# A change to a kernel

A Trainium2 kernel in Tile. Each change is traced through the code before it is run; then its result is given, and at the end why.

## The inputs

From the reference program:

~~~python
D_MODEL = 1024
BATCH = 1
SEQ = 1024
DEPTH = 2
N_EVEN = (DEPTH + 1) // 2
N_ODD = DEPTH // 2
ALPHA = (2.0 * DEPTH) ** 0.25
BETA = (8.0 * DEPTH) ** -0.25
LN_EPS = 1e-5
CONV_DIM = D_MODEL // 2
CONV_WIDTH = 31
SGU_DIM = D_MODEL // 2
SGU_GROUPS = 4
SGU_GROUP_DIM = SGU_DIM // SGU_GROUPS
CHUNK = 128
AB_IN = 2 * CONV_DIM + 2 * SGU_DIM
AB_MIX = CONV_DIM + SGU_DIM
RWKV_HEAD = 64
RWKV_HEADS = D_MODEL // RWKV_HEAD
DECAY_LORA = 64
AAA_LORA = 64
GATE_LORA = 128
GN_EPS = 64e-5
FFN_HIDDEN = -(-8 * D_MODEL // (3 * 256)) * 256
kernel_name = 'hybrid_conv_sgu_rwkv7_deepnorm'
~~~

The reference program's inputs, by name, type and shape:

~~~text
x: float32 [1, 1024, 1024]
ab_w_in: float32 [1, 1024, 2048]
ab_b_in: float32 [1, 2048]
conv_w: float32 [1, 31, 1, 512]
conv_b: float32 [1, 512]
conv_norm_g: float32 [1, 512]
conv_norm_b: float32 [1, 512]
sgu_norm_g: float32 [1, 512]
sgu_norm_b: float32 [1, 512]
sgu_w: float32 [1, 4, 128, 128]
sgu_b: float32 [1, 4, 128]
ab_w_out: float32 [1, 1024, 1024]
ab_b_out: float32 [1, 1024]
rwkv_mu: float32 [1, 6, 1024]
rwkv_w_rkv: float32 [1, 3, 1024, 1024]
rwkv_w0: float32 [1, 1024]
rwkv_w_w1: float32 [1, 1024, 64]
rwkv_w_w2: float32 [1, 64, 1024]
rwkv_a0: float32 [1, 1024]
rwkv_a_w1: float32 [1, 1024, 64]
rwkv_a_w2: float32 [1, 64, 1024]
rwkv_g_w1: float32 [1, 1024, 128]
rwkv_g_w2: float32 [1, 128, 1024]
rwkv_k_k: float32 [1, 1024]
rwkv_k_a: float32 [1, 1024]
rwkv_r_k: float32 [1, 16, 64]
rwkv_ln_g: float32 [1, 1024]
rwkv_ln_b: float32 [1, 1024]
rwkv_w_out: float32 [1, 1024, 1024]
ffn_w_in: float32 [2, 1024, 5632]
ffn_w_out: float32 [2, 2816, 1024]
ln_mix_g: float32 [2, 1024]
ln_mix_b: float32 [2, 1024]
ln_ffn_g: float32 [2, 1024]
ln_ffn_b: float32 [2, 1024]
~~~

## The kernel

This version passes the check below. Parts that the changes do not touch are left out, as marked.

~~~python
from contextlib import ExitStack
import itertools
import math
import concourse.bass as bass
import concourse.tile as tile
from concourse import mybir
from concourse.masks import make_identity
F32 = mybir.dt.float32
F32R = mybir.dt.float32r
F16 = mybir.dt.float16
U8 = mybir.dt.uint8
U32 = mybir.dt.uint32
AF = mybir.ActivationFunctionType
ALU = mybir.AluOpType
PSUM = bass.MemoryType.PSUM
DRAM = bass.MemoryType.DRAM
P = 128
D = 1024
T = 1024
KT = 8
TH = 512
HID = 2816
NHT = HID // P
TAPS = 31
ALPHA = 4.0 ** 0.25
LN_EPS = 1e-5
GN_EPS = 64e-5
CDEC = math.exp(-0.5)
NH = 16
COLS = [("b_in", 12), ("conv_w", 4 * TAPS), ("conv_b", 4), ("cn_g", 4), ("cn_b", 4),
        ("mu", 48), ("w0", 8), ("a0", 8), ("k_k", 8), ("k_a", 8), ("r_k", 8),
        ("mix0_g", 8), ("mix0_b", 8), ("ffn0_g", 8), ("ffn0_b", 8), ("mix1_g", 8), ("mix1_b", 8)]
COFF = {}
_o = 0
for _n, _c in COLS:
    COFF[_n] = _o
    _o += _c
NCOLS = _o
ROWS = ["ab_b_out", "mix0_g", "mix0_b", "ffn0_g", "ffn0_b", "mix1_g", "mix1_b", "ffn1_g", "ffn1_b",
        "rln_g", "rln_b"]
HROWS = ["b_v", "sn_g", "sn_b", "sgu_b"]
class Ctx:
    pass
def f(ap):
    return ap.bitcast(F32)
SLOT = 1056
N_ARENA, N_W, N_RAW, N_T = 33, 9, 4, 8
NB_A, NB_B, NB_C = 3, 3, 2
FIRST = 7
LN_A = {3: (0,), 4: (1,), 5: (2,), 6: (3,)}
JP = 4
KEEP = 6
BANKS = "bbbaaacc"
HG = 4
INV = 1
YLATE = 0
ORDER = "CIPCDIPICICCEIPDIEDPPICIPICICIPCI"
SCAN_EARLY = 32
E_EARLY, E_LOAD, E_TURN, E_PER, E_LN = 2, (175, 153, 140, 29), 33, 1, 1
CONV_DVE = ((0, 0), (1, 0), (2, 0), (3, 0), (3, 1))
CONV_POOL = ((0, 1), (1, 1), (2, 1))
CONV_B = 1
PUMP = dict(dve=5, pool=4)
def build(tc, xT, xtok, w_ab, w_abv, w_abo, cols, rows, hrows, sguw, f_in, f_out, w_r, w_k, w_v, w_o,
          l_w1, l_a1, l_g1, l_w2, l_a2, l_g2, out, dbg=None):
    nc = tc.nc
    c = Ctx()
    c.tc, c.nc = tc, nc
    c.first_loads = None
    with ExitStack() as es:
        setup(c, es, rows, hrows)
        dram = es.enter_context(tc.tile_pool(name="dram", bufs=1, space=DRAM))
        xres = dram.tile([T, D], F32, name="xres")
        scr = {n: dram.tile([8, P, 8, P], F32, name=f"scr_{n}") for n in ("R", "K", "KN", "KA", "SW")}
        scrv = dram.tile([T, D], F32, name="scr_v")
        scry = dram.tile([T, D], F32, name="scr_y")
        def show(n, tiles):
            if dbg is not None and n in dbg:
                for i, a in enumerate(tiles):
                    nc.sync.dma_start(dbg[n][i * P:(i + 1) * P, :], a)
        res = [dram.tile([T, D], F32, name=f"res{i}") for i in range(2)]
        hscr = dram.tile([NHT, P, T], F32, name="scr_h")
        xc = phase_a(c, xT, xtok, w_ab, w_abv, w_abo, sguw, cols, res[0])
        def masks():
            c.scan = scan_const(c)
        x1 = ffn(c, 0, xc, f_in, f_out, "mix0", "ffn0", res[0], hscr, fp32_out=True, spill=xres, aside=masks)
        if dbg is not None and "b" in dbg:
            nc.sync.dma_start(dbg["b"], xres)
        scan = phase_d(c, scr, scrv, scry, l_g2)
        phase_c(c, x1, scr, scrv, w_r, w_k, w_v, l_w1, l_a1, l_g1, l_w2, l_a2, scan)
        if dbg is not None and "R" in dbg:
            for n in scr:
                nc.sync.dma_start(dbg[n], scr[n])
            nc.sync.dma_start(dbg["V"], scrv)
        xc = phase_e(c, scry, xres, w_o, scan, res[1])
        if dbg is not None and "Y" in dbg:
            nc.sync.dma_start(dbg["Y"], scry)
        ffn(c, 1, xc, f_in, f_out, "mix1", "ffn1", res[1], hscr, final=out)
def setup(c, es, rows, hrows):
    nc, tc = c.nc, c.tc
    const = es.enter_context(tc.tile_pool(name="const", bufs=1))
    c.pool = es.enter_context(tc.tile_pool(name="arena", bufs=1))
    c.psum = es.enter_context(tc.tile_pool(name="psum", bufs=1, space=PSUM))
    c.const = const
    colt = const.tile([P, NCOLS], F32, name="colt")
    c.colt = colt
    c.col = lambda n, i=0: colt[:, COFF[n] + i:COFF[n] + i + 1]
    c.colr = lambda n, i, k: colt[:, COFF[n] + i:COFF[n] + i + k]
    c.row = lambda n: rows[ROWS.index(n):ROWS.index(n) + 1, :]
    c.hrow = lambda n: hrows[HROWS.index(n):HROWS.index(n) + 1, :]
    c.ident = const.tile([P, P], F32, name="ident")
    make_identity(nc, c.ident)
    c.mhalf = const.tile([P, 64], F32, name="mhalf")
    nc.vector.memset(c.mhalf, -0.5)
def big(c, name, dtype=F32, cols=1024):
    t = c.pool.tile([P, SLOT * 4 // mybir.dt.size(dtype)], dtype, name=name, tag="big", bufs=N_ARENA)
    return t[:, 0:cols]
def tmp(c, name, dtype=F32):
    return c.pool.tile([P, 512], dtype, name=name, tag="t", bufs=N_T)
def small(c, shape, name, tag, bufs=4):
    return c.pool.tile(shape, F32, name=name, tag=tag, bufs=bufs)
def bank(c, which, name, shape=None, dtype=F32):
    return c.psum.tile(shape or [P, 512], dtype, name=name, tag="ps" + which,
                       bufs=dict(a=NB_A, b=NB_B, c=NB_C)[which])
def bcast_row(c, row_ap, n, name):
    t = c.pool.tile([P, 1024], F32, name=name, tag="row", bufs=2)
    c.nc.sync.dma_start(t[:, 0:n], row_ap[:, 0:n].to_broadcast([P, n]))
    return t
def raw_load(c, src, n=1024):
    raw = c.pool.tile([P, 1024], F32, name="wraw", tag="wraw", bufs=N_RAW)
    d = c.nc.sync.dma_start(raw[:, 0:n], src)
    if c.first_loads:
        after(c, d, c.first_loads)
    return raw
def load_unit(c, src, arena=False, lo_eng=None):
    nc = c.nc
    raw = raw_load(c, src)
    if arena:
        hi, lo = big(c, "whi", F32R), big(c, "wlo", F32R)
    else:
        hi = c.pool.tile([P, 1024], F32R, name="whi", tag="w", bufs=N_W)
        lo = c.pool.tile([P, 1024], F32R, name="wlo", tag="w", bufs=N_W)
    nc.scalar.copy(hi, raw)
    (lo_eng or nc.vector).tensor_tensor(lo, raw, f(hi), op=ALU.subtract)
    return hi, lo
def split(c, hi, lo, src, on_act=True, eng=None):
    nc = c.nc
    if on_act:
        nc.scalar.copy(hi, src)
    else:
        nc.vector.tensor_copy(hi, src)
    return (eng or nc.vector).tensor_tensor(lo, src, f(hi), op=ALU.subtract)
def pace(c, ins):
    return after(c, ins, c.last_mm)
def after(c, ins, dep):
    c.tc.add_manual_dep(ins.ins, dep.ins.name, mybir.DependencyInfo(
        mybir.DependencyClass.NoSync, mybir.DependencyReason.SCHED_ONLY), reason="pace")
    return ins
def act_half(c, name):
    r = []
    for q in range(4):
        hi = big(c, f"{name}h", F32R).rearrange("p (k t) -> p k t", k=2)
        lo = big(c, f"{name}l", F32R).rearrange("p (k t) -> p k t", k=2)
        r.append((hi, lo))
    return r
def mm3(c, ps, lhs, rhs, start, stop, ls, rs):
    nc = c.nc
    (ah, al), (bh, bl) = lhs, rhs
    nc.tensor.matmul(ps, ls(ah), rs(bh), start=start, stop=False)
    nc.tensor.matmul(ps, ls(ah), rs(bl), start=False, stop=False)
    c.last_mm = nc.tensor.matmul(ps, ls(al), rs(bh), start=False, stop=stop)
def proj_T(c, ps, unit, xs, m=P):
    for k in range(KT):
        mm3(c, ps, unit, xs[k // 2], k == 0, k == KT - 1, lambda w: w[:, k * m:(k + 1) * m],
            lambda a: a[:, k % 2, 0:TH])
def proj_tok(c, ps, units, xs, t, turn=None):
    for k in range(KT):
        mm3(c, ps, xs[k // 2], units[k // 2], k == 0, k == KT - 1, lambda a: a[:, k % 2, t * P:(t + 1) * P],
            lambda w: w[:, (k % 2) * 512:(k % 2) * 512 + 512])
        if turn:
            turn(k)
def norm_stats(c, n):
    return small(c, [P, n // 512, 6], "bst", f"bst{n // 512}")
def norm(c, dst, src, n, st=None, shift=False):
    nc = c.nc
    if st is None:
        st = norm_stats(c, n)
        for i in range(n // 512):
            nc.vector.bn_stats(st[:, i, :], src[:, i * 512:(i + 1) * 512])
    mv = small(c, [P, 2], "bmv", "bmv")
    nc.vector.bn_aggr(mv, st)
    ve = small(c, [P, 1], "ve", "ve")
    nc.vector.tensor_scalar_add(ve, mv[:, 1:2], LN_EPS)
    r = small(c, [P, 1], "rstd", "rstd")
    c.last_pow = nc.gpsimd.tensor_tensor(r, ve, c.mhalf[:, 0:1], op=ALU.pow)
    if dst is None and not shift:
        return mv[:, 0:1], r
    nb = small(c, [P, 1], "nb", "nb")
    nc.vector.scalar_tensor_tensor(nb, mv[:, 0:1], -1.0, r, op0=ALU.mult, op1=ALU.mult)
    if dst is None:
        return nb, r
    nc.scalar.activation(dst, src, AF.Identity, bias=nb, scale=r)
def ln_to_T(c, acc, tt, gname, dest, norms, fp32_out=False, st=None):
    nc = c.nc
    norm(c, acc, acc, D, st)
    nc.sync.dma_start(norms[tt * P:(tt + 1) * P, :], acc)
    h, col = tt // 4, (tt % 4) * P
    if not fp32_out:
        xt = dest.x[tt] = big(c, "xt").rearrange("p (k t) -> p k t", k=KT)
    for q in range(2):
        pt = bank(c, "b", "pt", [P, 4, P])
        for j in range(4):
            nc.tensor.transpose(pt[:, j, :], acc[:, (q * 4 + j) * P:(q * 4 + j + 1) * P], c.ident)
        for j in range(4):
            k = q * 4 + j
            d = dest[h][k // 2][:, k % 2, 1 + col:1 + col + P] if fp32_out else xt[:, k, :]
            if j % 2 == 0:
                nc.vector.tensor_scalar(d, pt[:, j, :], c.col(gname + "_g", k), c.col(gname + "_b", k),
                                        op0=ALU.mult, op1=ALU.add)
            else:
                nc.scalar.activation(d, pt[:, j, :], AF.Identity, bias=c.col(gname + "_b", k),
                                     scale=c.col(gname + "_g", k))
        if not fp32_out and h == 0:
            dest.put(c, ("11", "21")[q], tt, xt[:, q * 4:q * 4 + 4, :])
class Seven:
    def __init__(self):
        self.x, self.B = [None] * 8, {}
    def put(self, c, name, t, src):
        if name not in self.B:
            self.B[name] = [tuple(big(c, "xc" + e, F32R).rearrange("p (k t) -> p k t", k=2) for e in "hl")
                            for _ in range(2)]
        s = slice(t % 4 * P, t % 4 * P + P)
        for e, (hi, lo) in enumerate(self.B[name]):
            split(c, hi[:, :, s], lo[:, :, s], src[:, 2 * e:2 * e + 2, :])
    def combine(self, c):
        sub = lambda d, a, b: c.nc.vector.tensor_tensor(d, a, b, op=ALU.subtract)
# ... lines 237 to 252 left out
def ln_gain(c, x, rows):
    c.nc.gpsimd.tensor_tensor(x, x, rows[0], op=ALU.mult)
    c.nc.gpsimd.tensor_tensor(x, x, rows[1], op=ALU.add)
def ln_rows(c, name):
    return bcast_row(c, c.row(name + "_g"), D, "g_row"), bcast_row(c, c.row(name + "_b"), D, "b_row")
def phase_a(c, xT, xtok, w_ab, w_abv, w_abo, sguw, cols, res):
    nc = c.nc
    xs, loads = [], []
    def load_x(h, qs=range(4)):
        if len(xs) <= h:
            xs.append(act_half(c, "x"))
        for q in qs:
            raw = big(c, "xraw")
            loads.append(nc.sync.dma_start(raw, xT[h, :, q * 1024:(q + 1) * 1024]))
            if len(loads) > 1:
                after(c, loads[-1], loads[-2])
            split(c, xs[h][q][0], xs[h][q][1], raw.rearrange("p (k t) -> p k t", k=2))
    yin = [None] * 4
    consts = {}
    def load_consts():
        ca, cb, cc = big(c, "ca"), big(c, "cb"), big(c, "cc")
        for d, n in ((ca[:, 0:512], "b_v"), (ca[:, 512:], "sn_g"), (cb[:, 0:512], "sn_b"), (cb[:, 512:], "sgu_b")):
            nc.sync.dma_start(d, c.hrow(n).to_broadcast([P, 512]))
            consts[n] = d
        wsT = cc[:, 0:512].rearrange("p (g t) -> p g t", g=4)
        nc.sync.dma_start(wsT, sguw)
        nc.gpsimd.affine_select(wsT, wsT, pattern=[[0, 4], [1, P]], compare_op=ALU.is_ge, fill=0.0, base=0,
                                channel_multiplier=-1)
        consts["wsT"] = wsT
    acc = [None] * 8
    queue, co = {}, []
    def pump(n=None):
        for k, g in list(queue.items()):
            for _ in range(n or PUMP[k]):
                if next(g, "end") == "end":
                    del queue[k]
                    break
    ready = set()
    done = {(j, h): False for j in range(4) for h in range(2)}
    def drain(h):
        while not all(done[j, h] for j in range(4)):
            pump(1)
    def in_proj():
        for j in range(4):
            if j == 0:
                load_x(0, [0])
                wv = load_unit(c, w_ab[0])
                wg = load_unit(c, w_ab[4])
                load_x(0, [1, 2, 3])
                nc.sync.dma_start(c.colt, cols)
                load_x(1)
                c.first_loads = loads[FIRST]
                load_consts()
            else:
                wv, wg = load_unit(c, w_ab[j]), load_unit(c, w_ab[4 + j])
            for h in range(2):
                pv = bank(c, "a", "pv")
                proj_T(c, pv, wv, xs[h])
                pump()
                pg = bank(c, "a", "pg")
                proj_T(c, pg, wg, xs[h])
                sg = tmp(c, "sg")
                nc.scalar.activation(sg, pg, AF.Sigmoid, bias=c.col("b_in", 4 + j))
                if j == h == 0:
                    co.extend([[big(c, "co").rearrange("p (k t) -> p k t", k=2) for _ in range(2)] for _ in range(2)])
                    queue.update(dve=conv_dve(), pool=conv_pool())
                if h == 0:
                    yin[j] = big(c, "yin", cols=30 + T)
                    nc.vector.memset(yin[j][:, 0:30], 0.0)
                nc.vector.scalar_tensor_tensor(yin[j][:, 30 + h * TH:30 + (h + 1) * TH], pv, c.col("b_in", j), sg,
                                               op0=ALU.add, op1=ALU.mult)
                ready.add((j, h))
                pump()
    def u_proj(j):
        wu = first_u if j == 0 else load_unit(c, w_ab[8 + j])
        for h in range(2):
            pu = bank(c, "a", "pu")
            proj_T(c, pu, wu, xs[h])
            if j == h == 0:
                v_mix(7, v)
            g = tmp(c, "ug")
            nc.scalar.activation(g, pu, AF.Gelu_apprx_tanh, bias=c.col("b_in", 8 + j))
            z = u[h][j // 2][:, j % 2, :]
            nc.vector.tensor_tensor(z, z, g, op=ALU.mult)
            pump()
        if j % 2 == 1:
            for h in range(2):
                split(c, yz[h][2 + j // 2][0], yz[h][2 + j // 2][1], u[h][j // 2])
    def v_proj(tt, units, v):
        p = bank(c, "a", "pvv")
        proj_tok(c, p, units, xs[tt // 4], tt % 4)
        v[tt] = tmp(c, "v")
        nc.vector.tensor_tensor(v[tt], p, consts["b_v"], op=ALU.add)
        nc.scalar.activation(v[tt], v[tt], AF.Gelu_apprx_tanh)
        mean, r = norm(c, None, v[tt], 512)
        nc.vector.scalar_tensor_tensor(v[tt], v[tt], mean, consts["sn_g"], op0=ALU.subtract, op1=ALU.mult)
        nc.vector.scalar_tensor_tensor(v[tt], v[tt], r, consts["sn_b"], op0=ALU.mult, op1=ALU.add)
    def v_mix(tt, v):
        h, t = tt // 4, tt % 4
        p = bank(c, "c", "psv", [P, 4, P])
        for g in range(4):
            nc.tensor.matmul(p[:, g, :], v[tt][:, g * P:(g + 1) * P], consts["wsT"][:, g, :], start=True, stop=True)
        for e in range(2):
            nc.vector.tensor_tensor(u[h][e][:, :, t * P:(t + 1) * P], p[:, 2 * e:2 * e + 2, :],
                                    consts["sgu_b"].rearrange("p (g t) -> p g t", g=4)[:, 2 * e:2 * e + 2, :],
                                    op=ALU.add)
    def taps(j, h):
        return (co[h][j // 2][:, j % 2, :], lambda i: yin[j][:, h * TH + i:h * TH + i + TH],
                lambda i: c.col("conv_w", j * TAPS + i), c.col("conv_b", j))
    def conv_dve():
        for j, h in CONV_DVE:
            while (j, h) not in ready:
                yield
            o, src, w, b = taps(j, h)
            pace(c, nc.vector.tensor_scalar(o, src(0), w(0), b, op0=ALU.mult, op1=ALU.add))
            for i in range(1, TAPS):
                yield
                pace(c, nc.vector.scalar_tensor_tensor(o, src(i), w(i), o, op0=ALU.mult, op1=ALU.add))
            done[j, h] = True
            yield
    def conv_pool():
        ring = Ring(c, "ctap", 512, 2)
        for j, h in CONV_POOL:
            while (j, h) not in ready:
                yield
            o, src, w, b = taps(j, h)
            pace(c, nc.scalar.activation(o, src(0), AF.Identity, bias=b, scale=w(0)))
            for i in range(1, TAPS):
                yield
                t_ = ring()
                pace(c, nc.scalar.activation(t_, src(i), AF.Copy, scale=w(i)))
                nc.gpsimd.tensor_tensor(o, t_, o, op=ALU.add)
            done[j, h] = True
            yield
    def conv_norm(tt):
        h, t = tt // 4, tt % 4
        pt = bank(c, "b", "ct", [P, 4, P])
        for j in range(4):
            nc.tensor.transpose(pt[:, j, :], co[h][j // 2][:, j % 2, t * P:(t + 1) * P], c.ident)
        nb, r = norm(c, None, pt.rearrange("p j t -> p (j t)"), 512, shift=True)
        for e in range(2):
            nc.scalar.activation(co[h][e][:, :, t * P:(t + 1) * P], pt[:, 2 * e:2 * e + 2, :], AF.Identity, bias=nb,
                                 scale=r)
    def conv_act(tt):
        h, t = tt // 4, tt % 4
        p2 = bank(c, "b", "ct2", [P, 4, P])
        for j in range(4):
            nc.tensor.transpose(p2[:, j, :], co[h][j // 2][:, j % 2, t * P:(t + 1) * P], c.ident)
        ys = tmp(c, "ys").rearrange("p (j t) -> p j t", j=4)
        for j in range(4):
            nc.scalar.activation(ys[:, j, :], p2[:, j, :], AF.Silu, bias=c.col("cn_b", j), scale=c.col("cn_g", j))
        for e in range(2):
            hi, lo = yz[h][e]
            split(c, hi[:, :, t * P:(t + 1) * P], lo[:, :, t * P:(t + 1) * P], ys[:, 2 * e:2 * e + 2, :])
    xc = Seven()
    def ln(tt):
        ln_to_T(c, acc[tt], tt, "mix0", xc, res)
    in_proj()
    units = [load_unit(c, w_abv[q]) for q in range(4)]
    u = [[big(c, "u").rearrange("p (k t) -> p k t", k=2) for _ in range(2)] for _ in range(2)]
    v = {}
    for tt in range(8):
        v_proj(tt, units, v)
        if tt == 7:
            first_u = load_unit(c, w_ab[8])
        pump()
        if tt > 0:
            v_mix(tt - 1, v)
    yz = [act_half(c, "yz") for _ in range(2)]
    for j in range(4):
        u_proj(j)
        if j == 0:
            drain(0)
            for t in range(4):
                conv_norm(t)
        elif j == 1:
            for t in range(4):
                conv_act(t)
    bo = [tmp(c, "bo_row") for _ in range(2)]
    for n in range(2):
        nc.sync.dma_start(bo[n], c.row("ab_b_out")[:, n * 512:(n + 1) * 512].to_broadcast([P, 512]))
    units = [load_unit(c, w_abo[q], arena=q >= 4) for q in range(8)]
    def out_proj(tt):
        h, t = tt // 4, tt % 4
        a = acc[tt] = big(c, "acc")
        raw = raw_load(c, xtok[tt * P:(tt + 1) * P, :])
        nc.scalar.activation(a, raw, AF.Copy, scale=ALPHA)
        for n in range(2):
            s = slice(n * 512, (n + 1) * 512)
            nc.gpsimd.tensor_tensor(a[:, s], a[:, s], bo[n], op=ALU.add)
        for n in range(2):
# ... lines 444 to 449 left out
    for tt in range(8):
# ... lines 451 to 461 left out
    for tt in range(4, 8):
        ln(tt)
    return xc
def ffn(c, layer, xc, f_in, f_out, before, lnname, res, hscr, fp32_out=False, final=None, spill=None, aside=None):
    nc = c.nc
    def block(src):
        t_ = c.pool.tile([P, 1024], F32R, name="wb", tag="w", bufs=N_W)
        hi, lo = t_[:, 0:512], t_[:, 512:1024]
        split(c, hi, lo, src)
        return hi, lo
    def prod(ps, w, name, start=False):
        for k in range(4):
            (ah, al), (bh, bl) = w, xc.B[name][k // 2]
            for i, (a_, b_) in enumerate(((ah, bh), (ah, bl), (al, bh))):
                c.last_mm = nc.tensor.matmul(ps, a_[:, k * P:(k + 1) * P], b_[:, k % 2, :],
                                             start=start and k == i == 0, stop=False, skip_group_check=True)
    done = {}
    def first(j, raw):
        keep_ = big(c, "p1")
        p1, sg = keep_[:, 0:512], keep_[:, 512:1024]
        px = bank(c, "a", "px")
        prod(px, block(raw[:, 0:512]), "11", True)
        nc.scalar.copy(p1, px)
        yield
        prod(px, block(raw[:, 512:1024]), "21")
        nc.scalar.activation(sg, px, AF.Silu)
        done[j] = p1, sg
        yield
    def hidden(j):
        raw, rup = raw_load(c, f_in[layer, 2 * j]), raw_load(c, f_in[layer, 2 * j + 1])
        half = None
        if j not in done:
            half = first(j, raw)
            next(half)
        a11, a12, a21, a22 = raw[:, 0:512], raw[:, 512:1024], rup[:, 0:512], rup[:, 512:1024]
        sums = [c.pool.tile([P, 1024], F32, name="sums", tag="row", bufs=2) for _ in range(2)]
        s1, s3, s2, s4 = [t_[:, e * 512:(e + 1) * 512] for t_ in sums for e in range(2)]
        nc.vector.tensor_tensor(s1, a21, a22, op=ALU.add)
        nc.vector.tensor_tensor(s2, s1, a11, op=ALU.subtract)
        nc.vector.tensor_tensor(s3, a11, a21, op=ALU.subtract)
        nc.vector.tensor_tensor(s4, a12, s2, op=ALU.subtract)
        py, pz = bank(c, "b", "py"), bank(c, "c", "pz")
        prod(py, block(s2), "t2", True)
        if half is None:
            p1 = done[j][0]
            u2 = tmp(c, "u2")
            nc.vector.tensor_tensor(u2, py, p1, op=ALU.add)
            prod(pz, block(s1), "t1", True)
            prod(py, block(s3), "t3")
        u3 = tmp(c, "u3")
        if half is not None:
            prod(pz, block(s1), "t1", True)
            next(half)
            p1 = done[j][0]
            u2 = tmp(c, "u2")
            nc.vector.tensor_tensor(u2, py, p1, op=ALU.add)
            prod(py, block(s3), "t3")
        p1, sg = done.pop(j)
        hf = big(c, "hf")
        nc.vector.tensor_tensor(u3, py, p1, op=ALU.add)
        nc.vector.tensor_tensor(u3, pz, u3, op=ALU.add)
        prod(py, block(a22), "t4")
        up = tmp(c, "up")
        nc.vector.tensor_tensor(up, py, p1, op=ALU.add)
# ... lines 526 to 529 left out
        nc.vector.tensor_tensor(hf[:, 512:1024], u3, u2, op=ALU.mult)
        nc.sync.dma_start(hscr[j], hf)
    acc, dest, kept = [None] * 8, [], {}
    def load_hidden(i):
        raw = raw_load(c, hscr[i])
        hi, lo = big(c, "hh", F32R), big(c, "hl", F32R)
        split(c, hi, lo, raw)
        return hi, lo
    def down(n):
# ... lines 539 to 541 left out
        def mm(tt, i, hs, w):
            if i == 0:
                ps[tt] = bank(c, BANKS[tt], "pd")
            mm3(c, ps[tt], hs, w, i == 0, i == NHT - 1, lambda y: y[:, tt * P:(tt + 1) * P], lambda w_: w_)
            if i == NHT - 1:
                if n == 0:
                    st[tt] = norm_stats(c, D)
                nc.vector.scalar_tensor_tensor(acc[tt][:, s], acc[tt][:, s], ALPHA, ps[tt], op0=ALU.mult, op1=ALU.add)
                nc.vector.bn_stats(st[tt][:, n, :], acc[tt][:, s])
        def load(i):
            hs = kept[i] if i in kept else load_hidden(i)
            if n == 0 and i in tail:
                kept[i] = hs
            return hs, block(raw_load(c, f_out[layer, i][:, s], 512)[:, 0:512])
        for i in range(NHT - KEEP if n else NHT):
            hs, w = load(i)
            if n == i == 0:
                for tt in range(8):
                    acc[tt] = big(c, "acc")
                    nc.sync.dma_start(acc[tt], res[tt * P:(tt + 1) * P, :])
                    ln_gain(c, acc[tt], rows_)
            for tt in range(8):
                mm(tt, i, hs, w)
        if n:
            ops = [load(i) for i in tail]
            for tt in range(8):
                for i, (hs, w) in zip(tail, ops):
                    mm(tt, i, hs, w)
                if final is not None:
                    ln_out(tt)
                elif tt > 1:
# ... lines 573 to 577 left out
    def ln_out(tt):
        a, rows_ = acc[tt], slice(tt * P, (tt + 1) * P)
        mean, r = norm(c, None, a, D, st[tt])
        if tt < 7:
            nb = small(c, [P, 1], "nb", "nb")
            nc.vector.scalar_tensor_tensor(nb, mean, -1.0, r, op0=ALU.mult, op1=ALU.mult)
        for n in range(2):
            s = slice(n * 512, (n + 1) * 512)
            if n == 0 and tt < 7:
                nc.scalar.activation(a[:, s], a[:, s], AF.Identity, bias=nb, scale=r)
                nc.gpsimd.tensor_tensor(a[:, s], a[:, s], g_row[:, s], op=ALU.mult)
                nc.gpsimd.tensor_tensor(a[:, s], a[:, s], b_row[:, s], op=ALU.add)
            else:
                nc.vector.scalar_tensor_tensor(a[:, s], a[:, s], mean, g_row[:, s], op0=ALU.subtract, op1=ALU.mult)
                nc.vector.scalar_tensor_tensor(a[:, s], a[:, s], r, b_row[:, s], op0=ALU.mult, op1=ALU.add)
            (nc.sync if n else nc.scalar).dma_start(final[rows_, s], a[:, s])
    def ln(tt):
        a = acc[tt]
        if tt % 4 == 0:
            if fp32_out:
                dest.append([big(c, "x1", cols=1056).rearrange("p (k t) -> p k t", k=2) for _ in range(4)])
                for q in range(4):
                    first = dest[-1][q][:, :, 0:1]
                    if tt == 0:
                        nc.vector.memset(first, 0.0)
                    else:
                        nc.vector.tensor_copy(first, dest[0][q][:, :, TH:TH + 1])
            else:
                dest.append(act_half(c, "xf"))
        ln_to_T(c, a, tt, lnname, dest, spill, fp32_out=fp32_out, st=st[tt])
    for j in range(JP):
        for _ in first(j, raw_load(c, f_in[layer, 2 * j])):
# ... lines 610 to 622 left out
def phase_c(c, x1, scr, scrv, w_r, w_k, w_v, l_w1, l_a1, l_g1, l_w2, l_a2, scan):
# ... lines 624 to 626 left out
    def spill(n, k, h, src):
        dst = scr[n][4 * h:4 * h + 4, :, k, :].rearrange("c p t -> p c t")
        nc.sync.dma_start(dst, src.rearrange("p (c t) -> p c t", c=4))
    c.omu = c.const.tile([P, 48], F32, name="omu")
    nc.vector.tensor_scalar(c.omu, c.colr("mu", 0, 48), -1.0, 1.0, op0=ALU.mult, op1=ALU.add)
    jobs = []
    def add(gen, steps):
        jobs.append([gen, steps])
    def step(left=1):
        n = -(-sum(j[1] for j in jobs) // (left + 1))
        for _ in range(n):
            if next(jobs[0][0], "end") == "end":
                assert jobs[0][1] == 1
            jobs[0][1] -= 1
            if not jobs[0][1]:
                jobs.pop(0)
    def flush():
        while jobs:
            step(0)
# ... lines 646 to 659 left out
    def heavy(h, i):
        r = []
        add(mix(h, i, r), KT)
        return r
    def light(h, i, src, m, func, out):
        pair = m == 64
        def steps():
            r = []
            if pair:
                u = c.pool.tile([P, 1024], F32R, name="whl", tag="w", bufs=N_W).rearrange("p (k e m) -> p k e m", k=KT, e=2)
# ... lines 670 to 674 left out
            def mm(k):
                if pair:
                    nc.tensor.matmul(p, u[:, k].rearrange("p e m -> p (e m)"), r[k // 2][0][:, k % 2, 0:TH],
                                     start=k == 0, stop=k == KT - 1, skip_group_check=True)
                    nc.tensor.matmul(p[0:m, :], u[:, k, 0, :], r[k // 2][1][:, k % 2, 0:TH],
                                     start=False, stop=k == KT - 1, skip_group_check=True)
                else:
                    mm3(c, p[0:m, :], u, r[k // 2], k == 0, k == KT - 1, lambda w: w[:, k * m:(k + 1) * m],
                        lambda a: a[:, k % 2, 0:TH])
# ... lines 684 to 702 left out
    def unit2(src):
        raw = raw_load(c, src)
        u = c.pool.tile([P, 1024], F32R, name="whl", tag="w", bufs=N_W)
        nc.scalar.copy(u, raw)
        nc.vector.tensor_tensor(u[64:], raw[64:], f(u[64:]), op=ALU.subtract)
        return u
    def lora2(u, hid, k):
        p = bank(c, "c", "pl")
        s = slice(k * P, (k + 1) * P)
        nc.tensor.matmul(p, u[:, s], hid[0], start=True, stop=False)
        c.last_mm = nc.tensor.matmul(p, u[0:64, s], hid[1], start=False, stop=True)
        return p
    def low_rank(h):
        hid = []
        for n in range(2):
            t_ = c.pool.tile([P, 1024], F32R, name="hid", tag="row", bufs=2)
            hid.append((t_[:, 0:512], t_[0:64, 512:1024]))
        light(h, 1, l_w1, 64, AF.Tanh, hid[0])
        add(w_steps(h, hid[0]), KT)
        light(h, 4, l_a1, 64, None, hid[1])
        return hid[1]
    def w_steps(h, hw):
        uw = unit2(l_w2)
        for k in range(KT):
            p = lora2(uw, hw, k)
            sw = sp()
            nc.scalar.activation(sw, p, AF.Sigmoid, bias=c.col("w0", k))
            spill("SW", k, h, sw)
            if k < KT - 1:
                yield
    def gate(h):
        light(h, 5, l_g1, P, AF.Sigmoid, [g[:, h * TH:(h + 1) * TH] for g in ghid])
# ... lines 735 to 784 left out
    def do_r(h, xi, rest=None):
        for k in range(KT):
            p = bank(c, "a", "pr")
            proj_T(c, p, load_unit(c, w_r[k]), xi)
            r = sp()
            nc.scalar.copy(r, p)
            spill("R", k, h, r)
            if rest and k == 0:
                rest()
            step(KT - 1 - k)
# ... lines 795 to 826 left out
def level_view(ap, m, second):
    v = ap.rearrange("p h (b e m) -> p h b e m", e=2, m=m)
    return v[:, :, :, 1 if second else 0, :]
def scan_const(c):
    nc, const = c.nc, c.const
    s = Ctx()
    PR = HG // 2
    s.sel2 = const.tile([P, 2], F32, name="sel2")
# ... lines 835 to 839 left out
    s.ident16 = const.tile([P, P], F16, name="ident16")
    nc.vector.tensor_copy(s.ident16, c.ident)
    s.rst = const.tile([P, PR, P], F32, name="rst")
    nc.vector.memset(s.rst, 1.0)
    nc.vector.memset(s.rst[:, :, 0:1], 0.0)
    s.mA = const.tile([P, 4, P], U8, name="mA")
    mtmp = lambda n: c.pool.tile([P, 1024], F32, name="mtmp", tag="row", bufs=2)[:, 0:n]
# ... lines 847 to 854 left out
    while m < P:
        nb = P // (2 * m)
        for which in (0, 1):
# ... lines 858 to 866 left out
            d = const.tile([P, HG, 64], U8, name=f"mk{m}_{which}")
# ... lines 868 to 871 left out
    s.rkb = const.tile([P, 8, 2], F32, name="rkb")
# ... lines 873 to 877 left out
    def __init__(self, c, name, n, count, dtype=F32):
        self.bufs, self.i = [], 0
        per = SLOT * 4 // mybir.dt.size(dtype) // n
        while len(self.bufs) < count:
            t = big(c, name, dtype, cols=per * n)
            for k in range(min(per, count - len(self.bufs))):
                self.bufs.append(t[:, k * n:(k + 1) * n])
    def __call__(self):
        r = self.bufs[self.i % len(self.bufs)]
        self.i += 1
        return r
def phase_d(c, scr, scrv, scry, l_g2):
    nc, tc, sc = c.nc, c.tc, c.scan
    NG = NH // HG
    PR = HG // 2
    W = PR * P
    NA = INV + 2
    A4 = lambda a: a.rearrange("p (a t) -> p a t", a=4)
    A2 = lambda a: a.rearrange("p (a t) -> p a t", a=PR)
    AH = lambda a: a.rearrange("p (h t) -> p h t", h=HG)
    flat = lambda a: a.rearrange("p a b -> p (a b)")
    ghid, R1 = c.ghid, {}
    def rings(plan, n, dtype=F32):
        pool, at = Ring(c, plan[0][0], n, sum(k for _, k in plan), dtype).bufs, 0
        for name, k in plan:
            r = Ring.__new__(Ring)
            r.bufs, r.i = pool[at:at + k], 0
            at += k
            R1[name] = r
# ... lines 907 to 918 left out
    AT = [[A4(at[(b * HG + h) // 2][:, (h % 2) * 512:(h % 2) * 512 + 512]) for h in range(HG)] for b in range(NA)]
    for i, t_ in enumerate(at):
# ... lines 921 to 927 left out
    S = [None] * NG
    fresh = [True]
    def keep(ins):
        if fresh[0]:
            pace(c, ins)
        fresh[0] = False
        c.last_mm = ins
    def mm(*a, **k):
        keep(nc.tensor.matmul(*a, **k))
    def tr(*a):
        keep(nc.tensor.transpose(*a))
# ... lines 939 to 1011 left out
        for nm, src in (("ktm", u.kt), ("btm", u.bt)):
# ... lines 1013 to 1031 left out
    def inverse(u):
        L, Tm, Tt = u.L, u.Tm, u.Tt
        v4 = lambda a, m: a.rearrange("p h (b m) -> p h b m", m=m)
        for m in (2, 4, 8, 16, 32, 64):
            G = AH(R1["G"]())
# ... lines 1037 to 1056 left out
    def chain(u, nxt):
        g, ch = u.g, u.ch
        A, S0 = u.AT, S[g]
# ... lines 1060 to 1062 left out
        def add(name, p, l, r):
            mm(p, l, r, start=name not in begun, stop=False, skip_group_check=True)
            begun.add(name)
        def tri(name, p, a, x):
            for e in range(2):
                r = slice(e * 64, e * 64 + 64)
                mm(p[r], a[:, r], x, start=(name, e) not in begun and name not in begun, stop=False,
                   skip_group_check=True)
                begun.add((name, e))
        def outer(name, p, a, x):
            for h in range(HG):
                e, k = h % 2, h // 2
                r = slice(e * 64, e * 64 + 64)
                mm(p[r, k, :], a[:, k, r], hs(x, h), start=(name, e) not in begun, stop=False, skip_group_check=True)
                begun.add((name, e))
# ... lines 1078 to 1102 left out
        U = R1["U"]()
        nc.scalar.copy(U, p1)
        yield
        py = bank(c, "a", "py")[:, 0:W]
# ... lines 1107 to 1111 left out
        yield
        if nxt is not None:
            outer("S", pS, u.btm, U)
            Sn, dS = A2(R1["S"]()), R1["dS"]().rearrange("p (k j) -> p k j", k=PR)
            for e in range(2):
                r = slice(e * 64, e * 64 + 64)
                if S0 is not None:
                    nc.vector.tensor_tensor(dS[r], pS[r], S0[r, :, r], op=ALU.add)
                else:
                    nc.vector.tensor_copy(dS[r], pS[r])
                nc.gpsimd.tensor_tensor(Sn[r, :, r], dS[r], nxt.dv[r].to_broadcast([64, PR, 64]), op=ALU.mult)
            S[g] = Sn
        yield
        for h in range(HG):
            tri("y", hs(py, h), A[h][:, 0, :], hs(U, h))
        st6 = small(c, [P, HG, 6], "st6", "st6", 2)
        mv = small(c, [P, HG, 2], "mv", "mv", 2)
        for h in range(HG):
            nc.vector.bn_stats(st6[:, h, :], hs(py, h))
            nc.vector.bn_aggr(mv[:, h, :], st6[:, h, :])
        ve = small(c, [P, HG], "gve", "gve", 2)
        nc.vector.tensor_scalar_add(ve, mv[:, :, 1], GN_EPS)
        rs = small(c, [P, HG], "grs", "grs", 2)
        nc.gpsimd.tensor_tensor(rs, ve, c.mhalf[:, 0:HG], op=ALU.pow)
        y = R1["y"]()
        v3 = lambda a: a.rearrange("p (h e) -> p h e", e=64)
        bc = lambda a: a.unsqueeze(2).to_broadcast([P, HG, 64])
        nc.vector.tensor_tensor(v3(y), v3(py), bc(mv[:, :, 0]), op=ALU.subtract)
        nc.gpsimd.tensor_tensor(v3(y), v3(y), bc(rs), op=ALU.mult)
# ... lines 1141 to 1147 left out
        gw = slice(g * W, (g + 1) * W)
        for i, (a, w) in enumerate(((0, 0), (0, 1), (1, 0))):
            mm(pg, ghid[a][:, ch * P:(ch + 1) * P], g2[w][:, gw], start=i == 0, stop=i == 2)
        gg = R1["gg"]()
# ... lines 1152 to 1157 left out
    def through(gen):
        for _ in gen:
            pass
# ... lines 1161 to 1165 left out
    def store(u):
        nc.sync.dma_start(scry[u.ch * P:(u.ch + 1) * P, u.g * W:(u.g + 1) * W], u.y)
    for i in range(-INV - 1, len(seq)):
        gens = {}
# ... lines 1170 to 1183 left out
        if i == 0:
            g2 = load_unit(c, l_g2)
            lg, lb = bcast_row(c, c.row("rln_g"), D, "rln_g"), bcast_row(c, c.row("rln_b"), D, "rln_b")
        for s in ORDER:
            if s in gens:
                fresh[0] = True
                next(gens[s], None)
                if s in "CIP":
# ... lines 1192 to 1196 left out
def phase_e(c, scry, xres, w_o, scan, res):
    nc = c.nc
    acc, xc, ys, st = [None] * 8, Seven(), [None] * 8, [None] * 8
    def last_unit():
        raw, r = raw_load(c, w_o[0, 3]), ([], [])
        for e in range(2):
            src = raw[:, e * 512:(e + 1) * 512]
            for lst, nm in zip(r, ("hi", "lo")):
                lst.append(tmp(c, "wq" + nm, F32R))
            split(c, r[0][e], r[1][e], src)
        return r
    def get_y(tt, b):
        y = raw_load(c, scry[tt * P:(tt + 1) * P, :])
        yh = big(c, "yh", F32R).rearrange("p (k t) -> p k t", k=KT)
        yl = big(c, "yl", F32R).rearrange("p (k t) -> p k t", k=KT)
        acc[tt] = big(c, "acc")
        nc.sync.dma_start(acc[tt], xres[tt * P:(tt + 1) * P, :])
        ln_gain(c, acc[tt], rows_)
        st[tt] = norm_stats(c, D)
        for q in range(2):
            pt = bank(c, b, "pt", [P, 4, P])
            for j in range(4):
                k = q * 4 + j
                c.last_mm = nc.tensor.transpose(pt[:, j, :], y[:, k * P:(k + 1) * P], c.ident)
            split(c, yh[:, q * 4:q * 4 + 4, :], yl[:, q * 4:q * 4 + 4, :], pt)
            yield
        ys[tt] = yh, yl
    def mmh(tt, n, b):
        p = bank(c, b, "po")
        for k in range(KT):
            mm3(c, p, ys[tt], units[n][k // 2], k == 0, k == KT - 1, lambda y_: y_[:, k, :],
                lambda w: w[k % 2] if isinstance(w, list) else w[:, (k % 2) * 512:(k % 2) * 512 + 512])
            yield
        an = acc[tt][:, n * 512:(n + 1) * 512]
        nc.vector.scalar_tensor_tensor(an, an, ALPHA, p, op0=ALU.mult, op1=ALU.add)
        nc.vector.bn_stats(st[tt][:, n, :], an)
    def ln(tt):
        ln_to_T(c, acc[tt], tt, "mix1", xc, res, st=st[tt])
    def early():
        for tt in range(E_EARLY):
            if tt == 0:
                yield from get_y(tt, "c")
            if tt + 1 < E_EARLY:
                yield from get_y(tt + 1, "c")
            yield from mmh(tt, 0, "c")
    def through(gen):
        for _ in gen:
            pass
    total = 32 * sum(ORDER.count(s) for s in "CIP") - SCAN_EARLY
    rows_ = [big(c, "g_row"), c.pool.tile([P, 1024], F32, name="b_row", tag="w", bufs=N_W)]
    for r, n in zip(rows_, ("ffn0_g", "ffn0_b")):
        nc.sync.dma_start(r, c.row(n).to_broadcast([P, D]))
    units, first, i = [[], []], early(), 0
    for i in range(total):
        next(scan)
        left = total - 1 - i
        for q in range(4):
            if left == E_LOAD[q]:
                units[0].append(load_unit(c, w_o[0, q]) if q < 3 else last_unit())
        if left < E_TURN:
            for _ in range(E_PER):
# ... lines 1258 to 1260 left out
    units[0][3] = load_unit(c, w_o[0, 3])
    units[1] = [load_unit(c, w_o[1, q], arena=True) for q in range(4)]
    done = E_EARLY
    for h in range(2):
        for tt in range(4 * h, 4 * h + 4):
            if ys[tt] is None:
                through(get_y(tt, "b"))
            if tt >= done:
                through(mmh(tt, h, "a"))
        if h == 0:
            for tt in range(4, 8):
                through(get_y(tt, "b"))
        for tt in range(4 * h, 4 * h + 4):
            through(mmh(tt, 1 - h, "a"))
            if tt % 4 >= E_LN:
                ln(tt - E_LN)
        for tt in range(4 * h + 4 - E_LN, 4 * h + 4):
            ln(tt)
    return xc
def layout(i):
    import numpy as np
    A = lambda n: np.ascontiguousarray(np.asarray(i[n]))
    x = A("x")[0]
    o = {}
    o["xT"] = np.ascontiguousarray(x.reshape(2, TH, KT, P).transpose(0, 3, 2, 1)).reshape(2, P, KT * TH)
    o["xtok"] = x
    def stat(w, n):
        return np.ascontiguousarray(w.reshape(KT, P, n, P).transpose(2, 1, 0, 3)).reshape(n, P, KT * P)
    def mov(w):
        return np.ascontiguousarray(w.reshape(4, 2, P, 512).transpose(0, 2, 1, 3)).reshape(4, P, 1024)
    w = A("ab_w_in")[0]
    o["w_ab"] = stat(w[:, :1536], 12)
    o["w_abv"] = mov(w[:, 1536:])
    o["w_abo"] = A("ab_w_out")[0].reshape(KT, P, D)
    colv = lambda v: v.reshape(-1, P).T
    b = A("ab_b_in")[0]
    vec = {"b_in": colv(b[:1536]),
           "conv_w": A("conv_w")[0, :, 0, :].reshape(TAPS, 4, P).transpose(2, 1, 0).reshape(P, 4 * TAPS),
           "conv_b": colv(A("conv_b")[0]), "cn_g": colv(A("conv_norm_g")[0]), "cn_b": colv(A("conv_norm_b")[0]),
           "mu": A("rwkv_mu")[0].reshape(6 * 8, P).T, "w0": colv(A("rwkv_w0")[0]), "a0": colv(A("rwkv_a0")[0]),
           "k_k": colv(A("rwkv_k_k")[0]), "k_a": colv(A("rwkv_k_a")[0]), "r_k": colv(A("rwkv_r_k")[0].reshape(-1))}
    for l in range(2):
        vec[f"mix{l}_g"], vec[f"mix{l}_b"] = colv(A("ln_mix_g")[l]), colv(A("ln_mix_b")[l])
        vec[f"ffn{l}_g"], vec[f"ffn{l}_b"] = colv(A("ln_ffn_g")[l]), colv(A("ln_ffn_b")[l])
    o["cols"] = np.ascontiguousarray(np.concatenate([vec[n] for n, _ in COLS], axis=1))
    rv = {"ab_b_out": A("ab_b_out")[0], "rln_g": A("rwkv_ln_g")[0], "rln_b": A("rwkv_ln_b")[0]}
    for l in range(2):
        rv[f"mix{l}_g"], rv[f"mix{l}_b"] = A("ln_mix_g")[l], A("ln_mix_b")[l]
        rv[f"ffn{l}_g"], rv[f"ffn{l}_b"] = A("ln_ffn_g")[l], A("ln_ffn_b")[l]
    o["rows"] = np.ascontiguousarray(np.stack([rv[n] for n in ROWS]))
    o["hrows"] = np.ascontiguousarray(np.stack([b[1536:], A("sgu_norm_g")[0], A("sgu_norm_b")[0],
                                                A("sgu_b")[0].reshape(-1)]))
    o["sguw"] = np.ascontiguousarray(A("sgu_w")[0].transpose(2, 0, 1))
    fi = A("ffn_w_in").reshape(2, KT, P, 2, NHT, P).transpose(0, 4, 3, 2, 1, 5)
    o["f_in"] = np.ascontiguousarray(fi).reshape(2, 2 * NHT, P, KT * P)
    o["f_out"] = A("ffn_w_out").reshape(2, NHT, P, D)
    wr = A("rwkv_w_rkv")[0]
    o["w_r"], o["w_k"] = stat(wr[0], 8), stat(wr[1], 8)
    o["w_v"] = np.stack([mov(wr[2][:, :512]), mov(wr[2][:, 512:])])
    wo = A("rwkv_w_out")[0]
    o["w_o"] = np.stack([mov(wo[:, :512]), mov(wo[:, 512:])])
    def l1(w):
        m = w.shape[1]
        t_ = w.reshape(KT, P, m).transpose(1, 0, 2).reshape(P, KT * m)
        return np.ascontiguousarray(np.concatenate([t_] * (1024 // (KT * m)), axis=1))
    o["l_w1"], o["l_a1"], o["l_g1"] = l1(A("rwkv_w_w1")[0]), l1(A("rwkv_a_w1")[0]), l1(A("rwkv_g_w1")[0])
    dup = lambda w: np.ascontiguousarray(np.concatenate([w, w], axis=0))
    o["l_w2"], o["l_a2"] = dup(A("rwkv_w_w2")[0]), dup(A("rwkv_a_w2")[0])
    o["l_g2"] = A("rwkv_g_w2")[0]
    return o
def kernel(**inputs):
    import concourse.bacc as _bacc
    import numpy as _np
    from concourse.bass_utils import run_bass_kernel_spmd as _run
    nc = _bacc.Bacc("TRN2", target_bir_lowering=False, num_devices=1, dynamic_dma_scratch_size=2048)
    arrays, args = {}, {}
    for n, a in layout(inputs).items():
        arrays[f"in_{n}_dram"] = a
        args[n] = nc.dram_tensor(f"in_{n}_dram", a.shape, mybir.dt.from_np(a.dtype), kind="ExternalInput").ap()
    args["out"] = nc.dram_tensor("out_0_dram", (T, D), F32, kind="ExternalOutput").ap()
    with tile.TileContext(nc) as tc:
        build(tc, **args)
    r = _run(nc, [arrays], core_ids=[0])
    return r.results[0]["out_0_dram"].reshape(1, T, D)
~~~

## The check

Each version is built for the chip and then run in the instruction-level simulator with its race detector on. The run must end, and the outputs must be finite and agree with the reference within bounds. A version can fail by a data race, a semaphore race, a deadlock, NaN or inf, wrong values, a read of memory that it has not written, or a refusal by the build. The simulator fills memory that was never written with NaN and refuses most reads of bytes that still belong to an earlier tile. Tile gives a tile its slot at its first write; tiles of one tag take their slots in the order in which the code first writes them, while other ready work may be reordered; a deadlock over slots is found when the kernel is built. The race detector takes semaphore waits and drains, with what follows from them, as order. Queue order serves between TensorE's matmuls and transposes, except in the row-tile case below; on another engine it does not order a compute instruction's write after an earlier compute instruction's read, whatever the distance. It also counts as data races, when nothing orders them, two engines on one PSUM bank and 32-partition quadrant, reads included; two matmuls from different row tiles of one tiling mode into one bank and quadrant; and two Pool instructions in which different Q7 cores both read or both write the same 16 partitions, the cores being counted from each operand's start partition. A wait on an engine's compute instruction covers its earlier compute instructions. Most reads of SBUF or PSUM bytes last written under another tensor's name are refused, padding included.

## Change 1, to the kernel above

~~~diff
--- before.py
+++ after.py
@@ -27,7 +27,7 @@
 GN_EPS = 64e-5
 CDEC = math.exp(-0.5)
 NH = 16
-COLS = [("b_in", 12), ("conv_w", 4 * TAPS), ("conv_b", 4), ("cn_g", 4), ("cn_b", 4),
+COLS = [("b_in", 12), ("conv_w", TAPS), ("conv_wp", 4 * 32), ("conv_b", 4), ("cn_g", 4), ("cn_b", 4),
         ("mu", 48), ("w0", 8), ("a0", 8), ("k_k", 8), ("k_a", 8), ("r_k", 8),
         ("mix0_g", 8), ("mix0_b", 8), ("ffn0_g", 8), ("ffn0_b", 8), ("mix1_g", 8), ("mix1_b", 8)]
 COFF = {}
@@ -57,10 +57,11 @@
 ORDER = "CIPCDIPICICCEIPDIEDPPICIPICICIPCI"
 SCAN_EARLY = 32
 E_EARLY, E_LOAD, E_TURN, E_PER, E_LN = 2, (175, 153, 140, 29), 33, 1, 1
-CONV_DVE = ((0, 0), (1, 0), (2, 0), (3, 0), (3, 1))
-CONV_POOL = ((0, 1), (1, 1), (2, 1))
+CONV_DVE = (0,)
+CONV_PE = (1, 2, 3)
 CONV_B = 1
-PUMP = dict(dve=5, pool=4)
+PUMP = dict(dve=5)
+TB = 8
 def build(tc, xT, xtok, w_ab, w_abv, w_abo, cols, rows, hrows, sguw, f_in, f_out, w_r, w_k, w_v, w_o,
           l_w1, l_a1, l_g1, l_w2, l_a2, l_g2, out, dbg=None):
     nc = tc.nc
@@ -302,7 +303,6 @@
                 nc.sync.dma_start(c.colt, cols)
                 load_x(1)
                 c.first_loads = loads[FIRST]
-                load_consts()
             else:
                 wv, wg = load_unit(c, w_ab[j]), load_unit(c, w_ab[4 + j])
             for h in range(2):
@@ -315,14 +315,46 @@
                 nc.scalar.activation(sg, pg, AF.Sigmoid, bias=c.col("b_in", 4 + j))
                 if j == h == 0:
                     co.extend([[big(c, "co").rearrange("p (k t) -> p k t", k=2) for _ in range(2)] for _ in range(2)])
-                    queue.update(dve=conv_dve(), pool=conv_pool())
+                    queue.update(dve=conv_dve())
+                    nc.vector.tensor_tensor(same, c.ident[:, 0:32], c.ident[:, 32:64], op=ALU.add)
+                    nc.vector.tensor_tensor(same, same, c.ident[:, 64:96], op=ALU.add)
+                    nc.vector.tensor_tensor(same, same, c.ident[:, 96:128], op=ALU.add)
                 if h == 0:
-                    yin[j] = big(c, "yin", cols=30 + T)
+                    yin[j] = big(c, "yin", cols=30 + T + 2)
                     nc.vector.memset(yin[j][:, 0:30], 0.0)
+                    nc.vector.memset(yin[j][:, 30 + T:], 0.0)
                 nc.vector.scalar_tensor_tensor(yin[j][:, 30 + h * TH:30 + (h + 1) * TH], pv, c.col("b_in", j), sg,
                                                op0=ALU.add, op1=ALU.mult)
                 ready.add((j, h))
                 pump()
+            if j in CONV_PE:
+                shifted(j)
+            if j - 1 in CONV_PE:
+                conv_pe(j - 1)
+    same = c.const.tile([P, 32], F32, name="same")
+    Y, Wd = {}, {}
+    def shifted(j):
+        Y[j] = [big(c, "ysh", cols=1052) for _ in range(4)]
+        for g in range(4):
+            for s_ in range(4):
+                nc.sync.dma_start(Y[j][g][32 * s_:32 * s_ + 32, :], yin[j][32 * g:32 * g + 32, s_:s_ + 1052])
+        w = small(c, [P, 32], "wtap", "wtap", 2)
+        nc.vector.tensor_copy(w, c.colr("conv_wp", j * 32, 32))
+        nc.vector.memset(w[96:128, 28:32], 0.0)
+        Wd[j] = c.pool.tile([P, 1024], F32, name="wdiag", tag="row", bufs=2)
+        nc.vector.tensor_tensor(Wd[j].rearrange("p (b c) -> p b c", c=32), w.unsqueeze(2).to_broadcast([P, 32, 32]),
+                                same.unsqueeze(1).to_broadcast([P, 32, 32]), op=ALU.mult)
+    def conv_pe(j):
+        for h in range(2):
+            p = bank(c, "c", "pcv")
+            for b in range(TB):
+                for g in range(4):
+                    c.last_mm = nc.tensor.matmul(
+                        p[32 * g:32 * g + 32, :], Wd[j][:, b * P + 32 * g:b * P + 32 * g + 32],
+                        Y[j][g][:, h * TH + 4 * b:h * TH + 4 * b + TH], start=b == 0, stop=b == TB - 1,
+                        skip_group_check=True)
+            nc.scalar.activation(co[h][j // 2][:, j % 2, :], p, AF.Identity, bias=c.col("conv_b", j))
+            done[j, h] = True
     def u_proj(j):
         wu = first_u if j == 0 else load_unit(c, w_ab[8 + j])
         for h in range(2):
@@ -360,7 +392,7 @@
         return (co[h][j // 2][:, j % 2, :], lambda i: yin[j][:, h * TH + i:h * TH + i + TH],
                 lambda i: c.col("conv_w", j * TAPS + i), c.col("conv_b", j))
     def conv_dve():
-        for j, h in CONV_DVE:
+        for j, h in itertools.product(CONV_DVE, range(2)):
             while (j, h) not in ready:
                 yield
             o, src, w, b = taps(j, h)
@@ -368,20 +400,6 @@
             for i in range(1, TAPS):
                 yield
                 pace(c, nc.vector.scalar_tensor_tensor(o, src(i), w(i), o, op0=ALU.mult, op1=ALU.add))
-            done[j, h] = True
-            yield
-    def conv_pool():
-        ring = Ring(c, "ctap", 512, 2)
-        for j, h in CONV_POOL:
-            while (j, h) not in ready:
-                yield
-            o, src, w, b = taps(j, h)
-            pace(c, nc.scalar.activation(o, src(0), AF.Identity, bias=b, scale=w(0)))
-            for i in range(1, TAPS):
-                yield
-                t_ = ring()
-                pace(c, nc.scalar.activation(t_, src(i), AF.Copy, scale=w(i)))
-                nc.gpsimd.tensor_tensor(o, t_, o, op=ALU.add)
             done[j, h] = True
             yield
     def conv_norm(tt):
@@ -408,6 +426,7 @@
     def ln(tt):
         ln_to_T(c, acc[tt], tt, "mix0", xc, res)
     in_proj()
+    load_consts()
     units = [load_unit(c, w_abv[q]) for q in range(4)]
     u = [[big(c, "u").rearrange("p (k t) -> p k t", k=2) for _ in range(2)] for _ in range(2)]
     v = {}
@@ -416,6 +435,8 @@
         if tt == 7:
             first_u = load_unit(c, w_ab[8])
         pump()
+        if tt == 1:
+            conv_pe(3)
         if tt > 0:
             v_mix(tt - 1, v)
     yz = [act_half(c, "yz") for _ in range(2)]
@@ -1293,10 +1314,13 @@
     o["w_abv"] = mov(w[:, 1536:])
     o["w_abo"] = A("ab_w_out")[0].reshape(KT, P, D)
     colv = lambda v: v.reshape(-1, P).T
+    def taps_by_four(w):
+        w = np.concatenate([w, w[-1:]]).reshape(TB, 4, 4, 4, 32)
+        return w.transpose(1, 4, 2, 0, 3).reshape(P, 4 * TB * 4)
     b = A("ab_b_in")[0]
     vec = {"b_in": colv(b[:1536]),
-           "conv_w": A("conv_w")[0, :, 0, :].reshape(TAPS, 4, P).transpose(2, 1, 0).reshape(P, 4 * TAPS),
-           "conv_b": colv(A("conv_b")[0]), "cn_g": colv(A("conv_norm_g")[0]), "cn_b": colv(A("conv_norm_b")[0]),
+           "conv_w": A("conv_w")[0, :, 0, :P].T,
+           "conv_wp": taps_by_four(A("conv_w")[0, :, 0, :]), "conv_b": colv(A("conv_b")[0]), "cn_g": colv(A("conv_norm_g")[0]), "cn_b": colv(A("conv_norm_b")[0]),
            "mu": A("rwkv_mu")[0].reshape(6 * 8, P).T, "w0": colv(A("rwkv_w0")[0]), "a0": colv(A("rwkv_a0")[0]),
            "k_k": colv(A("rwkv_k_k")[0]), "k_a": colv(A("rwkv_k_a")[0]), "r_k": colv(A("rwkv_r_k")[0].reshape(-1))}
     for l in range(2):
@@ -1332,7 +1356,7 @@
     import concourse.bacc as _bacc
     import numpy as _np
     from concourse.bass_utils import run_bass_kernel_spmd as _run
-    nc = _bacc.Bacc("TRN2", target_bir_lowering=False, num_devices=1, dynamic_dma_scratch_size=2048)
+    nc = _bacc.Bacc("TRN2", target_bir_lowering=False, num_devices=1, dynamic_dma_scratch_size=1024)
     arrays, args = {}, {}
     for n, a in layout(inputs).items():
         arrays[f"in_{n}_dram"] = a
~~~

### Trace

1. Hunks in order.
 - `COLS`: `conv_w` shrinks from 124 columns to 31, and `conv_wp` adds 128. `colt` grows by 35 columns.
 - Constants: `CONV_DVE=(0,)`, `CONV_PE=(1,2,3)`, `PUMP` without `pool`, `TB=8`.
 - `in_proj`: `load_consts()` leaves. The pool generator leaves. Three DVE adds build `same`. `yin` has 1056 columns and a second memset. `shifted(j)` and `conv_pe(j-1)` are called.
 - New `same` (const), `Y` (4 `big` per j), `w` (tag `wtap`), `Wd` (tag `row`), `pcv` (PSUM `c`).
 - `conv_dve` iterates a product; `conv_pool` is gone.
 - `load_consts()` follows `in_proj()`, and `conv_pe(3)` runs at tt==1.
 - Host layout: `conv_w` for the first 128 channels, `taps_by_four`.
 - DMA scratch goes from 2048 to 1024.

2. Name binding. `same`, `Y` and `Wd` are assigned below `def in_proj` but above the call `in_proj()`, so the closures find them. `itertools` is imported. No printed line still names `conv_pool` or `CONV_POOL`.

3. Column table. `taps(0,h)` reads `c.col("conv_w", 0*31+i)` with i up to 30, inside 31 columns. The host array `[0,:,0,:P].T` is [128,31]. `conv_wp` is [128, 4*8*4=128], which matches. `colt` arrives in j==0, before any reader, and Tile tracks that DMA.

4. Tap layout. Is the permutation right? `np.concatenate([w, w[-1:]])` gives (32,512), reshaped as (b 8, s 4, j 4, g 4, c 32). `transpose(1,4,2,0,3)` gives (s,c,j,b,g), so row 32s+c, column 32j+4b+g holds tap 4b+s of channel 128j+32g+c. `shifted` copies columns 32j..32j+31 into `w`. The repeated tap 31 sits at s=3, b=7, that is rows 96..127, columns 28..31, exactly what `memset(w[96:128, 28:32], 0.0)` clears. The memset starts on a quadrant and covers 32 partitions.

5. Diagonal. `same[p,m]` sums `ident[p, 32q+m]` over q = 0..3, so it is 1 where p%32==m. `Wd[p, 32n+m] = w[p,n]*same[p,m]`. `conv_pe` takes columns b*128+32g..+32, block n=4b+g, which agrees with step 4. The DVE operands all start at partition 0 and lie in SBUF; the two-input quadrant hazard does not arise.

6. Shifted data. `Y[j][g][32s+c, x] = yin[j][32g+c, s+x]`, x in 0..1051. The matmul contracts 128 partitions: output row 32g+m at time t gets the sum over s of tap(4b+s) * yin[32g+m, h*512+4b+s+t]. Over b this is taps 0..31 with tap 31 zero. `taps` uses `yin[:, h*TH+i+t]`, the same indexing. First trip: h=0, b=0, columns 0..511. Middle trip: h=0, b=4, columns 16..527. Last: h=1, b=7, columns 540..1051, the end of Y.

7. Unwritten bytes. The largest source column is s=3, 3+1051=1054. `yin` has columns 0..29 memset, 30..1053 from the two halves, and 1054..1055 from `memset(yin[j][:, 30+T:], 0.0)`. With it, the product for tap 31 is 0. All of Y's 1052 columns are filled by four DMAs of 32 partitions. `shifted(j)` comes after both h trips, so both halves are traced first. The SBUF side steps partitions in dim 0 only.

8. PSUM bits. Does `start=b==0` for g=1 clear g=0's bits in the same bank? Each output is `p[32*g:32*g+32]`, a separate quadrant. The Trainium skill's PSUM page states that a first matmul clears its bank only on the quadrants its output touches. Each quadrant has one start at b=0 and seven accumulating writes. Closed. Contraction is over all 128 partitions every time, so there is a single row tile; only column tiles differ, and the TensorE page accepts output starts 0/32/64/96. Output is 512 fp32, one bank. Both operands are F32, as in `v_mix`.

9. PSUM slots. Tag `psc` has 2 slots. `conv_pe` takes one per h, read by one ACT activation and then free. `v_mix` takes the next. The activation waits on the last matmul, and the next owner of the bank waits on the activation. No two engines meet in a bank.

10. `co` writers. ACT writes `co[h][j//2][:, j%2]` for j=1..3, DVE writes only `co[h][0][:,0]`. The ranges are disjoint, and all are written before `conv_norm` transposes them.

11. `big` slots, 33. During x loading: 16 x tiles plus at most 8 `xraw`, with `co[0][0]` and `yin[0]`: 26. At `shifted(2)`: 16 + co 2 + yin 0 and 2 + Y1 4 + Y2 4 = 28. At `shifted(3)`, Y1's readers in `conv_pe(1)` are already traced: 16+2+2+Y2 4+Y3 4 = 28. Then `conv_pe(2)` brings co to 4. `load_consts`: 16+4+yin[0]+Y3 4+3 = 28. u is first written in `v_mix(0)`, after `conv_pe(3)` lets Y3 go: 16+4+3+4, plus at most yin[0], = 28. Even counting a late Y3 gives 32. At yz's first writes the constants are dead after `v_mix(7)`: 16+4+4+8 = 32. No wait points forward.

12. Other tags. `row`, 2 slots: Wd1, Wd2, then Wd3 needs Wd1, whose last reader `conv_pe(1)` is traced in trip j=2, before `shifted(3)`. `wtap`, 2 slots, each released by its `Wd` product. The sync queue's Y DMAs for j=3 wait on VectorE's writes of `yin[3]`, and on TensorE work whose weights and Y data were issued earlier on that queue. No cycle.

13. Generators. `conv_dve` has 2*31=62 resumptions. Pumps give 5 after (0,0), then 10 per half for 7 halves, 75, enough to finish inside `in_proj`. (0,1) is ready after 15 resumptions, ahead of the 32nd. `conv_pe` sets the six others before `drain(0)`, so its `while` does not spin on an empty queue. Any drain in left-out lines (out_proj's surroundings) finds everything done.

14. Moved constants. First uses are `consts["b_v"]` in `v_proj(0)` and `wsT` in `v_mix`, both after the new call.

15. SBUF growth: colt 140, `same` 128, `wtap` 2*128=256, 524 bytes. Scratch falls by 1024, if that argument is bytes per partition, so the sum falls. The full total cannot be formed because `scan_const` is partly left out. Scratch serves SWDGE; every printed DMA is on sync or scalar, so the smaller ring has no printed user. The Trainium skill does not say whether a minimum exists.

16. Weighing. No fault was found. The riskiest new access is the DMA read of `yin` column 1054 and its product with tap 31; `memset(yin[j][:, 30+T:], 0.0)` and the zeroed `w[96:128, 28:32]` close it. The next risk, four starts in one bank, closes by quadrant-wise clearing. What remains is the builder's view of the 1024-byte scratch and of column tiles at 96. The forecast is a pass.

Verdict before the run: it passes the check (chance of passing: 87 in 100).

### Result

The version passed the check. It also gave the right result on a Trainium2 chip.

## Why change 1 passed

A near version was refused by the build:

~~~text
ValueError: only gpsimd can initiate dmas that cast (dtypes that differ, or float32r to float32r), but attempted to cast in_=AP(tensor=Tile(name='yh_419', shape=VecI64([128, 1056]), dtype=dt.float32r, base_partition=0, manual_sbuf_range=None, manual_base_name=None, donated_from=None), offset=0, ap=[[1056, 32], [1, 1052]], const_val=None, runtime_checks=(), dep_tracking_offset=None) to out=AP(tensor=Tile(name='ysh_423', shape=VecI64([128, 1056]), dtype=dt.float32r, base_partition=0, manual_sbuf_range=None, manual_base_name=None, donated_from=None), offset=0, ap=[[1056, 32], [1, 1052]], const_val=None, runtime_checks=(), dep_tracking_offset=None)
[cut]
~~~

From that version to this one (the hunks that bear on the fault; 3 others are left out):

~~~diff
--- before.py
+++ after.py
@@ -335,33 +335,23 @@
     Y, Wd = {}, {}
     def shifted(j):
-        yh, yl = big(c, "yh", F32R, cols=1056), big(c, "yl", F32R, cols=1056)
-        split(c, yh, yl, yin[j])
-        Y[j] = [[big(c, "ysh", F32R, cols=1052) for _ in range(4)] for _ in range(2)]
-        for src, dst in zip((yh, yl), Y[j]):
-            for g in range(4):
-                for s_ in range(4):
-                    nc.sync.dma_start(dst[g][32 * s_:32 * s_ + 32, :], src[32 * g:32 * g + 32, s_:s_ + 1052])
+        Y[j] = [big(c, "ysh", cols=1052) for _ in range(4)]
+        for g in range(4):
+            for s_ in range(4):
+                nc.sync.dma_start(Y[j][g][32 * s_:32 * s_ + 32, :], yin[j][32 * g:32 * g + 32, s_:s_ + 1052])
         w = small(c, [P, 32], "wtap", "wtap", 2)
-        wh = c.pool.tile([P, 32], F32R, name="wth", tag="wth", bufs=2)
-        wl = c.pool.tile([P, 32], F32R, name="wtl", tag="wtl", bufs=2)
         nc.vector.tensor_copy(w, c.colr("conv_wp", j * 32, 32))
         nc.vector.memset(w[96:128, 28:32], 0.0)
-        split(c, wh, wl, w)
-        Wd[j] = []
-        for x in (wh, wl):
-            d = c.pool.tile([P, 1024], F32R, name="wdiag", tag="row", bufs=2)
-            nc.vector.tensor_tensor(d.rearrange("p (b c) -> p b c", c=32), f(x).unsqueeze(2).to_broadcast([P, 32, 32]),
-                                    same.unsqueeze(1).to_broadcast([P, 32, 32]), op=ALU.mult)
-            Wd[j].append(d)
+        Wd[j] = c.pool.tile([P, 1024], F32, name="wdiag", tag="row", bufs=2)
+        nc.vector.tensor_tensor(Wd[j].rearrange("p (b c) -> p b c", c=32), w.unsqueeze(2).to_broadcast([P, 32, 32]),
+                                same.unsqueeze(1).to_broadcast([P, 32, 32]), op=ALU.mult)
     def conv_pe(j):
         for h in range(2):
             p = bank(c, "c", "pcv")
             for b in range(TB):
-                for i, (a, y) in enumerate(((0, 0), (0, 1), (1, 0))):
-                    for g in range(4):
-                        c.last_mm = nc.tensor.matmul(
-                            p[32 * g:32 * g + 32, :], Wd[j][a][:, b * P + 32 * g:b * P + 32 * g + 32],
-                            Y[j][y][g][:, h * TH + 4 * b:h * TH + 4 * b + TH], start=b == i == 0,
-                            stop=b == TB - 1 and i == 2, skip_group_check=True)
+                for g in range(4):
+                    c.last_mm = nc.tensor.matmul(
+                        p[32 * g:32 * g + 32, :], Wd[j][:, b * P + 32 * g:b * P + 32 * g + 32],
+                        Y[j][g][:, h * TH + 4 * b:h * TH + 4 * b + TH], start=b == 0, stop=b == TB - 1,
+                        skip_group_check=True)
             nc.scalar.activation(co[h][j // 2][:, j % 2, :], p, AF.Identity, bias=c.col("conv_b", j))
             done[j, h] = True
~~~

The most breakable place is the path from `yin[j]` to `Y[j][g]`. `shifted` issues its copies with `nc.sync.dma_start`, and the Sync queue cannot cast. Here `Y[j] = [big(c, "ysh", cols=1052) for _ in range(4)]` takes the default `dtype=F32`, and `yin[j]` is F32 too, so the copies are plain. `Wd[j]` is F32 as well, so the matmul operands match.

The near version split `yin[j]` into `yh` and `yl` of `F32R` and sent those through the same queue into `F32R` `ysh` tiles. The message names `yh_419` and `ysh_423`, with 32 rows of 1052 elements. Equal dtypes do not help: it counts float32r to float32r as a cast that only gpsimd may initiate. The Trainium skill's DMA page agrees that a float32r source is read as float32, so a float32r destination always casts, and casts are SWDGE only.

The arithmetic then holds by `nc.vector.memset(yin[j][:, 30 + T:], 0.0)` and `nc.vector.memset(w[96:128, 28:32], 0.0)`. They write the padding and clear the duplicated tap. The four `start=b == 0` matmuls write four separate quadrants, and by the PSUM page each start clears only its own quadrant.

The trace in hindsight. Steps 4 to 8 carried the forecast on layout, padding and PSUM quadrants. No step tested the dtype of the new DMAs, the point on which the near version fell; step 15 only noted which queues they use.

Step 11 is false at "At yz's first writes" with "16+4+4+8 = 32": the split ending `u_proj(1)` first writes 4 `yz` tiles, giving 16+4+4+4 = 28. `conv_act` adds 4 after two `u` tiles are dead, giving 16+4+2+8 = 30. Step 13 is false at "(0,1) is ready after 15 resumptions": `ready.add` precedes the second pump, so it is 10. Neither changes the finding.

The result settles step 15's doubt about the 1024 scratch and step 16's about column tiles at 96, on the simulator and, by its own run, the chip.

To carry over. When a change adds SBUF copies on the Sync or Scalar queue, check both operand dtypes as well as shapes: float32r on both sides still counts as a cast, while plain F32 passes.
